# A change to a kernel

A Trainium2 kernel in raw Bass. Each change is traced through the code before it is run; then its result is given, and at the end why.

## The inputs

From the reference program:

~~~python
D_MODEL = 1024
BATCH = 1
SEQ = 256
DEPTH = 1
N_META = 16
N_HEADS = 8
HEAD_DIM = 64
ATTN_WIDTH = N_HEADS * HEAD_DIM
IDX_HEADS = 8
IDX_DIM = 64
TOPK_MAX = 256
Q_BLOCK = 64
CONV_CH = 512
CONV_WIDTH = 31
N_BUCKETS = 32
MAX_DISTANCE = 128
N_EXPERTS = 32
TOP_K_EXPERTS = 4
D_FF = 1024
SWIGLU_LIMIT = 7.0
SWIGLU_ALPHA = 1.702
EPS = 1e-6
IDX_SCALE = (IDX_DIM ** -0.5) * (IDX_HEADS ** -0.5)
COL_Q = ATTN_WIDTH
COL_K = ATTN_WIDTH
COL_V = ATTN_WIDTH
COL_IQ = IDX_HEADS * IDX_DIM
COL_IK = IDX_DIM
COL_IW = IDX_HEADS
COL_GLU = 2 * CONV_CH
COL_GATE = 2 * D_MODEL
SPLIT_POINTS = (COL_Q,
                COL_Q + COL_K,
                COL_Q + COL_K + COL_V,
                COL_Q + COL_K + COL_V + COL_IQ,
                COL_Q + COL_K + COL_V + COL_IQ + COL_IK,
                COL_Q + COL_K + COL_V + COL_IQ + COL_IK + COL_IW,
                COL_Q + COL_K + COL_V + COL_IQ + COL_IK + COL_IW + COL_GLU)
_drawn_inputs = setup_inputs
def setup_inputs(seed: int = 0) -> dict:
    key = jax.random.key(seed)
    ks = jax.random.split(key, 24)
    f32 = jnp.float32
    nrm = lambda k, shape, s: jax.random.normal(k, shape, f32) * s
    return {
        "x": nrm(ks[0], (BATCH, SEQ, D_MODEL), 1.0),
        "meta_tokens": nrm(ks[1], (N_META, D_MODEL), 1.0),
        "rel_bias": nrm(ks[2], (N_BUCKETS, N_HEADS), 0.5),
        "norm_mix": 1.0 + nrm(ks[3], (DEPTH, D_MODEL), 0.02),
        "w_in": nrm(ks[4], (DEPTH, D_MODEL, IN_COLS), D_MODEL ** -0.5),
        "b_gate": nrm(ks[5], (DEPTH, 2 * D_MODEL), 0.1),
        "w_attn_out": nrm(ks[6], (DEPTH, ATTN_WIDTH, D_MODEL), ATTN_WIDTH ** -0.5),
        "conv_w": nrm(ks[7], (DEPTH, CONV_WIDTH, CONV_CH), CONV_WIDTH ** -0.5),
        "conv_b": nrm(ks[8], (DEPTH, CONV_CH), 0.01),
        "conv_ln_g": 1.0 + nrm(ks[9], (DEPTH, CONV_CH), 0.02),
        "conv_ln_b": nrm(ks[10], (DEPTH, CONV_CH), 0.01),
        "w_conv_out": nrm(ks[11], (DEPTH, CONV_CH, D_MODEL), CONV_CH ** -0.5),
        "w_out": nrm(ks[12], (DEPTH, D_MODEL, D_MODEL), D_MODEL ** -0.5),
        "norm_ffn": 1.0 + nrm(ks[13], (DEPTH, D_MODEL), 0.02),
        "w_router": nrm(ks[14], (DEPTH, D_MODEL, N_EXPERTS), D_MODEL ** -0.5),
        "b_router": nrm(ks[15], (DEPTH, N_EXPERTS), 0.01),
        "w_up_gate": nrm(ks[16], (DEPTH, N_EXPERTS, D_MODEL, 2 * D_FF), D_MODEL ** -0.5),
        "b_up_gate": nrm(ks[17], (DEPTH, N_EXPERTS, 2 * D_FF), 0.01),
        "w_down": nrm(ks[18], (DEPTH, N_EXPERTS, D_FF, D_MODEL), D_FF ** -0.5),
        "b_down": nrm(ks[19], (DEPTH, N_EXPERTS, D_MODEL), 0.01),
        "norm_final": 1.0 + nrm(ks[20], (D_MODEL,), 0.02),
    }
def setup_inputs(seed=0):
    import zlib
    import numpy as np
    out = dict(_drawn_inputs(seed))
    spreads = {}
    factors = {'conv_b': 4.287,
     'conv_ln_g': 3.755,
     'conv_ln_b': 8.0,
     'b_router': 3.087,
     'b_up_gate': 8.0,
     'b_down': 8.0,
     'norm_final': 2.952}
    for name, (base, spread) in spreads.items():
        noise = np.random.default_rng([zlib.crc32(name.encode()), seed]).standard_normal(out[name].shape)
        drawn = base * np.exp(spread * noise) if base else spread * noise
        out[name] = __import__('jax').numpy.asarray(drawn.astype(out[name].dtype))
    for name, factor in factors.items():
        out[name] = (out[name] * factor).astype(out[name].dtype)
    return out
~~~

## The kernel

This version passes the check below. Parts that the changes do not touch are left out, as marked.

~~~python
from contextlib import ExitStack
import numpy as np
import concourse.bass as bass
from concourse import mybir
F32 = mybir.dt.float32
I32 = mybir.dt.int32
U32 = mybir.dt.uint32
ALU = mybir.AluOpType
ACT = mybir.ActivationFunctionType
AX_X = mybir.AxisListType.X
P = 128
META = 16
D = 1024
KD = D // P
SEQ = 256
QT = SEQ // P
T = META + SEQ
HEADS = 8
DH = 64
HP = HEADS // 2
TOPK = 64
IDX_SCALE = (64 ** -0.5) * (8 ** -0.5)
CH = 512
CT = CH // P
TAPS = 31
NB = 32
E = 32
FF = 1024
CAP = 64
PASSES = SEQ // CAP
PAIRS = E // 2
EPS = 1e-6
FAR = -1.0e30
TAKEN = -3.0e38
NTOE = 2 * T - 1
C_Q, C_K, C_V, C_IQ, C_IK, C_IW, C_GLU, C_GATE = 0, 512, 1024, 1536, 2048, 2112, 2120, 3144
UNIT_COLS = 256
SLOT = 2048
KEY0 = [0, META, META + P]
KEYN = [META, P, P]
SEEN = [META + P, T]
FRONT = [("in", C_GLU + CH), ("in", C_GLU), ("in", C_GLU + CH + UNIT_COLS), ("in", C_GLU + UNIT_COLS),
# ... lines 43 to 47 left out
NF = len(FRONT)
UP_UNITS, DOWN_UNITS = KD, FF // P
PAIR_UNITS = 2 * UP_UNITS + DOWN_UNITS
BODY_UNITS = 2 * PAIR_UNITS
RING = 12
assert BODY_UNITS % RING == 0
TURNS = BODY_UNITS // RING
V_MIX, V_FFN, V_CB, V_LG, V_LB, V_BG = 0, 8, 16, 20, 24, 28
V_ROWS = 44
def slot_of(u):
    return u % RING
def loads_before(u):
    return u // RING
def layer(nc, x, meta, rel_bias, norm_mix, w_in, b_gate, w_attn_out, conv_w, conv_b, ln_g, ln_b,
          w_conv_out, w_out, norm_ffn, w_router, b_router, w_ug, b_ug, w_down, b_down, norm_final,
          bucket_rows, out):
    with ExitStack() as ctx:
        def sb(name, shape, dt=F32):
            return ctx.enter_context(nc.sbuf_tensor(name, shape, dt))
        def sem(name):
            return ctx.enter_context(nc.semaphore(name))
        ring = sb("ring", [P, RING, SLOT])
# ... lines 70 to 74 left out
        h_scaled = gate_region[:, 0:2 * D].rearrange("p (i n) -> p i n", i=2)
        picked = gate_region[:, 2 * D:4 * D].rearrange("p (b k n) -> p b k n", b=2, k=KD)
# ... lines 77 to 79 left out
        glu_steps = hn_region[:, 0:4 * 512].rearrange("p (i n) -> p i n", i=4)
        iq_region = sb("iq_region", [P, 4 * SEQ + 2 * T])
# ... lines 82 to 84 left out
        pick = iq_region[:, 0:512].rearrange("p (i n) -> p i n", i=QT)[:, :, 0:P]
        give = iq_region[:, 512:1024].rearrange("p (i n) -> p i n", i=QT)[:, :, 0:P]
        give_t = iq_region[:, 1024:1280]
        choose = iq_region[:, 1280:1536].rearrange("p (b n) -> p b n", b=2)
# ... lines 89 to 91 left out
        bu_sb = qk_region[0:E, 0:2 * FF]
        bd_sb = qk_region[0:E, 2 * FF:2 * FF + D]
        prob_region = sb("prob_region", [P, HEADS * (SEEN[0] + SEEN[1])])
# ... lines 95 to 97 left out
        pt_region = sb("pt_region", [P, 3 * HEADS * P])
# ... lines 99 to 104 left out
        v_sb = sb("v_sb", [P, 3, 512])
        glu_region = sb("glu_region", [P, CT * (TAPS - 1 + T)])
        glu = glu_region[:, :].rearrange("p (c t) -> p c t", c=CT)
        y_pair = glu_region[:, 0:D]
        conv_region = sb("conv_region", [P, CT * SEQ])
        conv = conv_region[:, :].rearrange("p (c t) -> p c t", c=CT)
        act_t = conv_region[:, :].rearrange("p (e f n) -> p e f n", e=2, f=8)
        glu_sig = sb("glu_sig", [P, 2, T])
        score = sb("score", [P, QT, T])
        seen_bias = sb("seen_bias", [P, QT, T])
        relu = glu_sig
        ln_rows = glu_region[:, 0:2 * SEQ].rearrange("p (i t) -> p i t", i=2)
        ident = sb("ident", [P, P])
        ones = sb("ones", [P, P])
        mean_w = sb("mean_w", [P, P])
        before = sb("before", [P, P])
        number = sb("number", [P, P])
        eps_col = sb("eps_col", [P, 1])
        vec_rows = pt_region[0:V_ROWS, 1600:1600 + P]
        vec = sb("vec", [P, V_ROWS])
# ... lines 125 to 149 left out
        counts = sb("counts", [P, 8])
        bodies = sb("bodies", [P, 1], I32)
        dram_toe = nc.dram_tensor("toeplitz_rows", (P, HEADS, NTOE), F32, kind="Internal").ap()
        ps = [ctx.enter_context(nc.psum_tensor(f"bank{i}", [P, 512], F32)) for i in range(8)]
        acc = ps[0:4]
        gate_ps, up_ps, t0_ps, t1_ps = ps[4:8]
# ... lines 156 to 164 left out
        slot_loaded = [sem(f"slot{i}_loaded") for i in range(RING)]
        unit_used = sem("unit_used")
# ... lines 167 to 221 left out
        pick_ready = sem("pick_ready")
        gather_ready = sem("gather_ready")
        picked_ready = sem("picked_ready")
        gate_read = sem("gate_read")
        clipped = sem("clipped")
        sig_ready = sem("sig_ready")
        act_ready = sem("act_ready")
        actt_ps_ready = sem("actt_ps_ready")
        actt_ready = sem("actt_ready")
        givet_ps_ready = sem("givet_ps_ready")
        givet_ready = sem("givet_ready")
        y_act = sem("y_act")
        y_dve = sem("y_dve")
        combined = sem("combined")
# ... lines 236 to 249 left out
        tiles += [("gate", i, 13 + i // 2, P * (i % 2)) for i in range(16)]
# ... lines 251 to 253 left out
        NT = len(tiles)
        U_AO, U_CO, U_WO = 21, 23, 25
        def read_by(n):
            if n >= NT:
                return tile_dve, 4 + n - NT + 1
            dve = sum(k == "a" for k, *_ in tiles[:n + 1])
            return (tile_dve, dve) if tiles[n][0] == "a" else (tile_act, n + 1 - dve)
# ... lines 261 to 307 left out
        def _(pool):
# ... lines 309 to 324 left out
            nc.gpsimd.iota(number[:], pattern=[[0, 2], [1, CAP]], base=0, channel_multiplier=0,
# ... lines 326 to 341 left out
        CONSTS = 13
        @block.scalar
        def _(act):
            chain = [0]
            def link(ins):
                chain[0] += 1
                ins.then_inc(act_chain, 1)
                act.wait_ge(act_chain, chain[0])
# ... lines 350 to 434 left out
            def softmax_exp(i):
                act.wait_ge(max_ready, i + 1)
                for h in range(HEADS):
                    nc.scalar.activation(probs[i][:, h, :], probs[i][:, h, :], ACT.Exp,
                                         bias=sneg[:, i, h:h + 1],
                                         accum_out=ssum[:, i, h:h + 1]).then_inc(exp_ready, 1)
# ... lines 441 to 464 left out
            read_tile(first["gate"] + 12)
# ... lines 466 to 504 left out
            with act.Fori(0, n_bodies) as g:
                for b in range(2):
                    def sigmoid(e):
                        act.wait_ge(gate_read, 4 * g + (2 * b + e + 1))
                        act.wait_ge(act_ready, 4 * g + (2 * b + e))
                        nc.scalar.activation(glu_steps[:, 1, :], glu_steps[:, 0, :], ACT.Sigmoid,
                                             scale=1.702).then_inc(sig_ready, 1)
                    def copy_act(e):
                        act.wait_ge(actt_ps_ready, 4 * g + (2 * b + e + 1))
                        nc.scalar.copy(act_t[:, e].rearrange("p (h j) n -> p j h n", h=2),
                                       t0_ps[:, :].rearrange("p (j h n) -> p j h n", j=4, h=2)
                                       ).then_inc(actt_ready, 1)
                    sigmoid(0)
                    copy_act(0)
                    act.wait_ge(givet_ps_ready, 2 * g + (b + 1))
                    nc.scalar.copy(give_t, t1_ps[:, 0:SEQ]).then_inc(givet_ready, 1)
                    sigmoid(1)
                    copy_act(1)
                    act.wait_ge(unit_used, g * BODY_UNITS + (NF + (b + 1) * PAIR_UNITS))
                    nc.scalar.copy(y_pair[:, 0:512], t0_ps[:, :]).then_inc(y_act, 1)
# ... lines 525 to 532 left out
        def _(dve):
            chain = [0]
            def link(ins, behind=0):
                chain[0] += 1
                ins.then_inc(dve_chain, 1)
                if chain[0] > behind:
                    dve.wait_ge(dve_chain, chain[0] - behind)
# ... lines 540 to 598 left out
            def softmax_logits(i):
                w = SEEN[i]
                dve.wait_ge(bias_ready, i + 1)
                for h in range(HEADS):
                    m = QT * HEADS + i * HEADS + h
                    dve.wait_ge(qk_ready, m + 1)
                    nc.vector.scalar_tensor_tensor(
                        out=probs[i][:, h, :], in0=ps[4 + m % 4][:, 0:w], scalar=DH ** -0.5,
                        in1=probs[i][:, h, :], op0=ALU.mult, op1=ALU.add).then_inc(logit_ready, 1)
                dve.wait_ge(logit_ready, HEADS * (i + 1))
                link(nc.vector.tensor_reduce(smax[:, i, :], probs[i], AX_X, ALU.max))
                nc.vector.tensor_scalar(sneg[:, i, :], smax[:, i, :], -1.0, None, ALU.mult).then_inc(max_ready, 1)
            def softmax_scale(i):
                dve.wait_ge(exp_ready, HEADS * (i + 1))
                link(nc.vector.reciprocal(srec[:, i, :], ssum[:, i, :]))
                nc.vector.tensor_tensor(probs[i], probs[i],
                                        srec[:, i, :].unsqueeze(2).broadcast_to([P, HEADS, SEEN[i]]),
                                        ALU.mult).then_inc(prob_ready, 1)
# ... lines 617 to 698 left out
            for q in range(1, PASSES):
                link(nc.vector.tensor_scalar(place[:, :, q * E:(q + 1) * E], place[:, :, 0:E],
                                             -float(q * CAP), None, ALU.add))
            for q in range(PASSES):
                link(nc.vector.tensor_copy(weight[:, :, q * E:(q + 1) * E], combine_w[:]))
            link(nc.vector.tensor_reduce(counts[:, 0:1], ps[5][:, QT * E:(QT + 1) * E], AX_X, ALU.max))
            for q in range(1, PASSES):
                link(nc.vector.tensor_scalar(counts[:, q:q + 1], counts[:, 0:1], float(q * CAP),
                                             float(PAIRS // 2), ALU.is_gt, ALU.mult))
            link(nc.vector.tensor_reduce(counts[:, 4:5], counts[:, 1:PASSES], AX_X, ALU.add))
# ... lines 709 to 712 left out
            def one_hot(pair_expert, b, dst, weighted, last):
                for i in range(QT):
                    for e in range(2):
                        ins = nc.vector.tensor_scalar(
                            dst[:, i, e * CAP:(e + 1) * CAP], number[:, 0:CAP],
                            place[:, i, bass.ds(pair_expert + e, 1)],
                            weight[:, i, bass.ds(pair_expert + e, 1)] if weighted else None,
                            ALU.is_equal, *([ALU.mult] if weighted else []))
                        ins.then_inc(pick_ready, 1)
            def plan_pick(pair_expert, bank, expert_mod):
                one_hot(pair_expert, 0, pick, False, False)
                for e in range(2):
                    nc.vector.tensor_copy(choose[0:E, bank, e * CAP:(e + 1) * CAP],
                                          ident[0:E, bass.ds(expert_mod + e, 1)].broadcast_to([E, CAP])
                                          ).then_inc(pick_ready, 1)
            def copy_picked(bank, value):
                dve.wait_ge(gather_ready, value)
                for q, src in enumerate((t0_ps, t1_ps)):
                    g_ffn = vec[:, V_FFN + 4 * q:V_FFN + 4 * q + 4].unsqueeze(2).broadcast_to([P, 4, P])
                    nc.vector.tensor_tensor(picked[:, bank, 4 * q:4 * q + 4, :],
                                            src[:, :].rearrange("p (k n) -> p k n", k=4), g_ffn,
                                            ALU.mult).then_inc(picked_ready, 1)
            plan_pick(0, 0, 0)
            copy_picked(0, 1)
            n_bodies = dve.value_load(bodies[0:1, 0:1], min_val=PAIRS // 2,
                                      max_val=PASSES * PAIRS // 2)
            with dve.Fori(0, n_bodies) as g:
                for b in range(2):
                    def swiglu(e):
                        dve.wait_ge(unit_used, g * BODY_UNITS + (NF + b * PAIR_UNITS + (e + 1) * UP_UNITS))
                        n = 4 * g + (2 * b + e + 1)
                        nc.vector.tensor_scalar(glu_steps[:, 0, :], gate_ps[:, :], 7.0, None,
                                                ALU.min).then_inc(gate_read, 1)
                        dve.wait_ge(act_ready, n - 1)
                        nc.vector.tensor_scalar(glu_steps[:, 2, :], up_ps[:, :], 7.0, -7.0, ALU.min,
                                                ALU.max).then_inc(clipped, 1)
                        dve.wait_ge(clipped, 2 * n - 1)
                        nc.vector.scalar_tensor_tensor(
                            out=glu_steps[:, 2, :], in0=glu_steps[:, 2, :], scalar=1.0, in1=glu_steps[:, 0, :],
                            op0=ALU.add, op1=ALU.mult).then_inc(clipped, 1)
                        dve.wait_ge(clipped, 2 * n)
                        dve.wait_ge(sig_ready, n)
                        nc.vector.tensor_tensor(glu_steps[:, 3, :], glu_steps[:, 2, :], glu_steps[:, 1, :],
                                                ALU.mult).then_inc(act_ready, 1)
                    one_hot(4 * g + 2 * b, b, give, True, False)
                    plan_pick(4 * g + (2 * b + 2), 1 - b, (4 * g + (2 * b + 2)) % E)
                    swiglu(0)
                    copy_picked(1 - b, 2 * g + (b + 2))
                    swiglu(1)
                    dve.wait_ge(unit_used, g * BODY_UNITS + (NF + (b + 1) * PAIR_UNITS))
                    nc.vector.tensor_copy(y_pair[:, 512:1024], t1_ps[:, :]).then_inc(y_dve, 1)
            dve.wait_ge(combined, n_bodies * 2)
# ... lines 765 to 775 left out
        def _(pe):
# ... lines 777 to 799 left out
            def front_unit(u, n, kk=KD):
                pe.wait_ge(slot_loaded[slot_of(u)], 16 * (loads_before(u) + 1))
                return ring[:, slot_of(u), 0:kk * n].rearrange("p (k n) -> p k n", k=kk)
# ... lines 803 to 961 left out
            def gather():
                for k in range(KD):
                    for i in range(QT):
                        ins = mm((t0_ps, t1_ps)[k // 4][:, (k % 4) * P:(k % 4 + 1) * P],
                                 h_scaled[:, i, k * P:(k + 1) * P], pick[:, i, :],
                                 start=(i == 0), stop=(i == QT - 1))
                ins.then_inc(gather_ready, 1)
            pe.wait_ge(pick_ready, 6)
            gather()
            n_bodies = pe.value_load(bodies[0:1, 0:1], min_val=PAIRS // 2,
                                     max_val=PASSES * PAIRS // 2)
            with pe.Fori(0, n_bodies) as g:
                for b in range(2):
                    def unit(j):
                        u = NF + b * PAIR_UNITS + j
                        pe.wait_ge(slot_loaded[slot_of(u)], g * (16 * TURNS) + 16 * (loads_before(u) + 1))
                        return ring[:, slot_of(u), :]
                    def up(e):
                        if e == 0:
                            pe.wait_ge(picked_ready, 4 * g + (2 * b + 2))
                        pe.wait_ge(clipped, 8 * g + 2 * (2 * b + e))
                        outs = [(gate_ps, 0), (gate_ps, 1), (up_ps, 0), (up_ps, 1)]
                        for c, (bank, half) in enumerate(outs):
                            mm(bank[half * CAP:(half + 1) * CAP, :], choose[0:E, b, e * CAP:(e + 1) * CAP],
                               bu_sb[:, c * 512:(c + 1) * 512], start=True, stop=False)
                        for k in range(UP_UNITS):
                            w = unit(e * UP_UNITS + k)
                            for c, (bank, half) in enumerate(outs):
                                ins = mm(bank[half * CAP:(half + 1) * CAP, :],
                                         picked[:, b, k, e * CAP:(e + 1) * CAP],
                                         w[:, c * 512:(c + 1) * 512], start=False, stop=(k == UP_UNITS - 1))
                            ins.then_inc(unit_used, 1)
                    def transpose_act(e):
                        pe.wait_ge(act_ready, 4 * g + (2 * b + e + 1))
                        for j in range(4):
                            ins = nc.tensor.transpose(t0_ps[:, j * P:(j + 1) * P],
                                                      glu_steps[:, 3, j * P:(j + 1) * P], ident[:])
                        ins.then_inc(actt_ps_ready, 1)
                    up(0)
                    pe.wait_ge(pick_ready, 20 * g + (6 + 10 * (b + 1)))
                    gather()
                    up(1)
                    pe.wait_ge(picked_ready, 4 * g + (2 * b + 4))
                    transpose_act(0)
                    for i in range(QT):
                        ins = nc.tensor.transpose(t1_ps[:, i * P:(i + 1) * P], give[:, i, :], ident[:])
                    ins.then_inc(givet_ps_ready, 1)
                    pe.wait_ge(actt_ready, 4 * g + (2 * b + 1))
                    transpose_act(1)
                    pe.wait_ge(actt_ready, 4 * g + (2 * b + 2))
                    pe.wait_ge(givet_ready, 2 * g + (b + 1))
                    for f in range(DOWN_UNITS):
                        w = unit(2 * UP_UNITS + f)
                        for c, bank in enumerate((t0_ps, t1_ps)):
                            for e in range(2):
                                ins = mm(bank[e * CAP:(e + 1) * CAP, :], act_t[:, e, f, :],
                                         w[:, e * D + c * 512:e * D + (c + 1) * 512],
                                         start=(f == 0), stop=(f == DOWN_UNITS - 1))
                        ins.then_inc(unit_used, 1)
                    pe.wait_ge(y_act, 2 * g + (b + 1))
                    pe.wait_ge(y_dve, 2 * g + (b + 1))
                    for i in range(QT):
                        for c in range(2):
                            ins = mm(acc[2 * i + c][:, :], give_t[:, i * P:(i + 1) * P],
                                     y_pair[:, c * 512:(c + 1) * 512], start=False, stop=False,
                                     skip_group_check=True)
                    ins.then_inc(combined, 1)
def bucket_rows():
    j = np.arange(NTOE)
    dist = T - 1 - j
    n = np.maximum(dist, 0)
    exact = NB // 2
    large = exact + (np.log(np.maximum(n, 1) / exact) / np.log(128 / exact) * (NB - exact)).astype(np.int32)
    bucket = np.where(n < exact, n, np.minimum(large, NB - 1))
    rows = np.zeros((NB + 1, NTOE), np.float32)
    rows[bucket[dist >= 0], j[dist >= 0]] = 1.0
    rows[NB, dist < 0] = FAR
    return rows
def kernel(**inputs):
# ... lines 1041 to 1049 left out
    for name in order:
        v = a[name] if name in whole else a[name][0]
        arrays["in_" + name] = v
        args.append(nc.dram_tensor("in_" + name, v.shape, F32, kind="ExternalInput").ap())
    arrays["in_bucket_rows"] = bucket_rows()
    args.append(nc.dram_tensor("in_bucket_rows", (NB + 1, NTOE), F32, kind="ExternalInput").ap())
    args.append(nc.dram_tensor("out", (SEQ, D), F32, kind="ExternalOutput").ap())
# ... lines 1057 to 1060 left out
~~~

## The check

Each version is built for the chip and then run in the instruction-level simulator with its race detector on. The run must end, and the outputs must be finite and agree with the reference within bounds. A version can fail by a data race, a semaphore race, a deadlock, NaN or inf, wrong values, a read of memory that it has not written, or a refusal by the build. The simulator fills memory that was never written with NaN and refuses most reads of bytes that still belong to an earlier tile.

## Change 1, to the kernel above

~~~diff
--- before.py
+++ after.py
@@ -27,7 +27,8 @@
 E = 32
 FF = 1024
 CAP = 64
-PASSES = SEQ // CAP
+PASS_CAP = 2 * CAP
+PASSES = SEQ // PASS_CAP
 PAIRS = E // 2
 EPS = 1e-6
 FAR = -1.0e30
@@ -82,9 +83,8 @@
         iq = iq_region[:, 0:4 * SEQ].rearrange("p (k t) -> p k t", k=4)
         ik_half = iq_region[:, 4 * SEQ:].rearrange("p (k t) -> p k t", k=2)
         attn = iq_region[:, 0:4 * SEQ].rearrange("p (k t) -> p k t", k=4)
-        pick = iq_region[:, 0:512].rearrange("p (i n) -> p i n", i=QT)[:, :, 0:P]
-        give = iq_region[:, 512:1024].rearrange("p (i n) -> p i n", i=QT)[:, :, 0:P]
-        give_t = iq_region[:, 1024:1280]
+        pick0 = iq_region[:, 0:512].rearrange("p (i n) -> p i n", i=QT)[:, :, 0:P]
+        give0 = iq_region[:, 512:1024].rearrange("p (i n) -> p i n", i=QT)[:, :, 0:P]
         choose = iq_region[:, 1280:1536].rearrange("p (b n) -> p b n", b=2)
         qk_region = sb("qk_region", [P, 4 * SEQ + HEADS * T])
         q_t = qk_region[:, 0:4 * SEQ].rearrange("p (k t) -> p k t", k=4)
@@ -102,17 +102,23 @@
         swish = pt_region[:, 2 * CT * SEQ:3 * CT * SEQ].rearrange("p (c t) -> p c t", c=CT)
         hf = pt_region[:, 0:KD * SEQ].rearrange("p (k t) -> p k t", k=KD)
         gfin = pt_region[:, 2 * D:3 * D]
-        v_sb = sb("v_sb", [P, 3, 512])
+        v_region = sb("v_region", [P, 3 * 512])
+        v_sb = v_region[:, :].rearrange("p (i n) -> p i n", i=3)
         glu_region = sb("glu_region", [P, CT * (TAPS - 1 + T)])
         glu = glu_region[:, :].rearrange("p (c t) -> p c t", c=CT)
-        y_pair = glu_region[:, 0:D]
         conv_region = sb("conv_region", [P, CT * SEQ])
         conv = conv_region[:, :].rearrange("p (c t) -> p c t", c=CT)
-        act_t = conv_region[:, :].rearrange("p (e f n) -> p e f n", e=2, f=8)
+        picked2 = pt_region[:, 0:2 * D].rearrange("p (k n) -> p k n", k=2 * KD)[:, 0:KD, :]
+        act_t = [conv_region[:, :].rearrange("p (e f n) -> p e f n", e=2, f=8),
+                 prob_region[:, 2 * D:3 * D].rearrange("p (e f n) -> p e f n", e=2, f=8)]
+        y_pair = [glu_region[:, 0:D], v_region[:, 0:D]]
         glu_sig = sb("glu_sig", [P, 2, T])
         score = sb("score", [P, QT, T])
         seen_bias = sb("seen_bias", [P, QT, T])
         relu = glu_sig
+        pick = [pick0, seen_bias[:, :, 0:P]]
+        give = [give0, v_region[:, D:D + SEQ].rearrange("p (i n) -> p i n", i=QT)]
+        give_t = [iq_region[:, 1024:1280], v_region[:, D + SEQ:D + 2 * SEQ]]
         ln_rows = glu_region[:, 0:2 * SEQ].rearrange("p (i t) -> p i t", i=2)
         ident = sb("ident", [P, P])
         ones = sb("ones", [P, P])
@@ -148,6 +154,8 @@
         place = sb("place", [P, QT, E * PASSES + 2])
         weight = sb("weight", [P, QT, E * PASSES + 2])
         counts = sb("counts", [P, 8])
+        fuller = sb("fuller", [P, PAIRS])
+        two_blocks = sb("two_blocks", [P, PAIRS * PASSES], I32)
         bodies = sb("bodies", [P, 1], I32)
         dram_toe = nc.dram_tensor("toeplitz_rows", (P, HEADS, NTOE), F32, kind="Internal").ap()
         ps = [ctx.enter_context(nc.psum_tensor(f"bank{i}", [P, 512], F32)) for i in range(8)]
@@ -220,19 +228,20 @@
         ct_ready = sem("ct_ready")
         plan_ready = sem("plan_ready")
         pick_ready = sem("pick_ready")
-        gather_ready = sem("gather_ready")
-        picked_ready = sem("picked_ready")
-        gate_read = sem("gate_read")
-        clipped = sem("clipped")
-        sig_ready = sem("sig_ready")
-        act_ready = sem("act_ready")
-        actt_ps_ready = sem("actt_ps_ready")
-        actt_ready = sem("actt_ready")
-        givet_ps_ready = sem("givet_ps_ready")
-        givet_ready = sem("givet_ready")
-        y_act = sem("y_act")
-        y_dve = sem("y_dve")
-        combined = sem("combined")
+        pick2_ready = sem("pick2_ready")
+        gather_ready = [sem("gather_ready"), sem("gather_ready_2")]
+        picked_ready = [sem("picked_ready"), sem("picked_ready_2")]
+        gate_read = [sem("gate_read"), sem("gate_read_2")]
+        clipped = [sem("clipped"), sem("clipped_2")]
+        sig_ready = [sem("sig_ready"), sem("sig_ready_2")]
+        act_ready = [sem("act_ready"), sem("act_ready_2")]
+        actt_ps_ready = [sem("actt_ps_ready"), sem("actt_ps_ready_2")]
+        actt_ready = [sem("actt_ready"), sem("actt_ready_2")]
+        givet_ps_ready = [sem("givet_ps_ready"), sem("givet_ps_ready_2")]
+        givet_ready = [sem("givet_ready"), sem("givet_ready_2")]
+        y_act = [sem("y_act"), sem("y_act_2")]
+        y_dve = [sem("y_dve"), sem("y_dve_2")]
+        combined = [sem("combined"), sem("combined_2")]
         sum_ready = sem("sum_ready")
         fin_ss = sem("fin_ss")
         fin_root = sem("fin_root")
@@ -322,7 +331,7 @@
                                         compare_op=ALU.is_ge, fill=FAR, base=META + i * P,
                                         pattern=[[-1, T]], channel_multiplier=1).then_inc(pool_done, 1)
             nc.gpsimd.memset(mean_w[:], 1.0 / CH).then_inc(pool_done, 1)
-            nc.gpsimd.iota(number[:], pattern=[[0, 2], [1, CAP]], base=0, channel_multiplier=0,
+            nc.gpsimd.iota(number[:], pattern=[[1, P]], base=0, channel_multiplier=0,
                            allow_small_or_imprecise_dtypes=True).then_inc(pool_done, 1)
             nc.gpsimd.memset(glu[:, :, 0:TAPS - 1], 0.0).then_inc(pool_done, 1)
             pool.wait_ge(pool_done, 7)
@@ -502,26 +511,42 @@
             act.wait_ge(plan_ready, 1)
             n_bodies = act.value_load(bodies[0:1, 0:1], min_val=PAIRS // 2,
                                       max_val=PASSES * PAIRS // 2)
+            for signal in (sig_ready[1], actt_ready[1], givet_ready[1], y_act[1], y_act[0]):
+                act.sem_inc(signal, 1)
+            def pair(g, b, blocks):
+                def sigmoid(e, q):
+                    act.wait_ge(gate_read[q], 4 * g + (2 * b + e + 1 + q))
+                    act.wait_ge(act_ready[0], 4 * g + (2 * b + e + 1 + q))
+                    if q == 0 and (blocks == 2 or e == 0):
+                        act.wait_ge(act_ready[1], 4 * g + (2 * b + e + 1))
+                    nc.scalar.activation(glu_steps[:, 1, :], glu_steps[:, 0, :], ACT.Sigmoid,
+                                         scale=1.702).then_inc(sig_ready[q], 1)
+                def copy_act(e, q):
+                    act.wait_ge(actt_ps_ready[q], 4 * g + (2 * b + e + 1 + q))
+                    nc.scalar.copy(act_t[q][:, e].rearrange("p (h j) n -> p j h n", h=2),
+                                   (gate_ps, t0_ps)[q][:, :].rearrange("p (j h n) -> p j h n", j=4, h=2)
+                                   ).then_inc(actt_ready[q], 1)
+                for e in range(2):
+                    for q in range(blocks):
+                        sigmoid(e, q)
+                        copy_act(e, q)
+                for q in range(blocks):
+                    act.wait_ge(givet_ps_ready[q], 2 * g + (b + 1 + q))
+                    nc.scalar.copy(give_t[q], t1_ps[:, q * SEQ:(q + 1) * SEQ]).then_inc(givet_ready[q], 1)
+                act.wait_ge(unit_used, g * BODY_UNITS + (NF + (b + 1) * PAIR_UNITS))
+                for q in range(blocks):
+                    nc.scalar.copy(y_pair[q][:, 0:512], (t0_ps, gate_ps)[q][:, :]).then_inc(y_act[q], 1)
+                if blocks == 1:
+                    for signal, n in ((sig_ready[1], 2), (actt_ready[1], 2), (givet_ready[1], 1), (y_act[1], 1)):
+                        act.wait_ge(signal, 2 * n * g + (n * b + 1))
+                        act.sem_inc(signal, n)
             with act.Fori(0, n_bodies) as g:
                 for b in range(2):
-                    def sigmoid(e):
-                        act.wait_ge(gate_read, 4 * g + (2 * b + e + 1))
-                        act.wait_ge(act_ready, 4 * g + (2 * b + e))
-                        nc.scalar.activation(glu_steps[:, 1, :], glu_steps[:, 0, :], ACT.Sigmoid,
-                                             scale=1.702).then_inc(sig_ready, 1)
-                    def copy_act(e):
-                        act.wait_ge(actt_ps_ready, 4 * g + (2 * b + e + 1))
-                        nc.scalar.copy(act_t[:, e].rearrange("p (h j) n -> p j h n", h=2),
-                                       t0_ps[:, :].rearrange("p (j h n) -> p j h n", j=4, h=2)
-                                       ).then_inc(actt_ready, 1)
-                    sigmoid(0)
-                    copy_act(0)
-                    act.wait_ge(givet_ps_ready, 2 * g + (b + 1))
-                    nc.scalar.copy(give_t, t1_ps[:, 0:SEQ]).then_inc(givet_ready, 1)
-                    sigmoid(1)
-                    copy_act(1)
-                    act.wait_ge(unit_used, g * BODY_UNITS + (NF + (b + 1) * PAIR_UNITS))
-                    nc.scalar.copy(y_pair[:, 0:512], t0_ps[:, :]).then_inc(y_act, 1)
+                    two = act.value_load(two_blocks[0:1, bass.ds(2 * g + b, 1)], min_val=0, max_val=1)
+                    with act.If(two > 0):
+                        pair(g, b, 2)
+                    with act.Else():
+                        pair(g, b, 1)
             for i in range(QT):
                 act.wait_ge(sum_ready, 2 * i + 2)
                 nc.scalar.activation(h_scaled[:, i, :], h2[:, i, :], ACT.Square,
@@ -698,70 +723,98 @@
             link(nc.vector.tensor_scalar(place[:, :, 0:E], place[:, :, 0:E], -1.0, None, ALU.add))
             for q in range(1, PASSES):
                 link(nc.vector.tensor_scalar(place[:, :, q * E:(q + 1) * E], place[:, :, 0:E],
-                                             -float(q * CAP), None, ALU.add))
+                                             -float(q * PASS_CAP), None, ALU.add))
             for q in range(PASSES):
                 link(nc.vector.tensor_copy(weight[:, :, q * E:(q + 1) * E], combine_w[:]))
-            link(nc.vector.tensor_reduce(counts[:, 0:1], ps[5][:, QT * E:(QT + 1) * E], AX_X, ALU.max))
-            for q in range(1, PASSES):
-                link(nc.vector.tensor_scalar(counts[:, q:q + 1], counts[:, 0:1], float(q * CAP),
-                                             float(PAIRS // 2), ALU.is_gt, ALU.mult))
-            link(nc.vector.tensor_reduce(counts[:, 4:5], counts[:, 1:PASSES], AX_X, ALU.add))
+            per_expert = ps[5][:, QT * E:(QT + 1) * E]
+            link(nc.vector.tensor_reduce(counts[:, 0:1], per_expert, AX_X, ALU.max))
+            link(nc.vector.tensor_scalar(counts[:, 4:5], counts[:, 0:1], float(PASS_CAP),
+                                         float(PAIRS // 2), ALU.is_gt, ALU.mult))
+            link(nc.vector.tensor_reduce(fuller[:], per_expert.rearrange("p (i e) -> p i e", e=2), AX_X, ALU.max))
+            for q in range(PASSES):
+                link(nc.vector.tensor_scalar(two_blocks[:, q * PAIRS:(q + 1) * PAIRS], fuller[:],
+                                             float(q * PASS_CAP + CAP), None, ALU.is_gt))
             link(nc.vector.tensor_scalar(bodies[:], counts[:, 4:5], float(PAIRS // 2), None, ALU.add))
             dve.wait_ge(gfin_loaded, 16)
             nc.vector.memset(counts[:, 6:7], 0.0).then_inc(plan_ready, 1)
             dve.wait_ge(plan_ready, 1)
-            def one_hot(pair_expert, b, dst, weighted, last):
+            def one_hot(pair_expert, q, dst, weighted, signal):
                 for i in range(QT):
                     for e in range(2):
-                        ins = nc.vector.tensor_scalar(
-                            dst[:, i, e * CAP:(e + 1) * CAP], number[:, 0:CAP],
+                        nc.vector.tensor_scalar(
+                            dst[:, i, e * CAP:(e + 1) * CAP], number[:, q * CAP:(q + 1) * CAP],
                             place[:, i, bass.ds(pair_expert + e, 1)],
                             weight[:, i, bass.ds(pair_expert + e, 1)] if weighted else None,
-                            ALU.is_equal, *([ALU.mult] if weighted else []))
-                        ins.then_inc(pick_ready, 1)
+                            ALU.is_equal, *([ALU.mult] if weighted else [])).then_inc(signal, 1)
             def plan_pick(pair_expert, bank, expert_mod):
-                one_hot(pair_expert, 0, pick, False, False)
+                one_hot(pair_expert, 0, pick[0], False, pick_ready)
                 for e in range(2):
                     nc.vector.tensor_copy(choose[0:E, bank, e * CAP:(e + 1) * CAP],
                                           ident[0:E, bass.ds(expert_mod + e, 1)].broadcast_to([E, CAP])
                                           ).then_inc(pick_ready, 1)
-            def copy_picked(bank, value):
-                dve.wait_ge(gather_ready, value)
-                for q, src in enumerate((t0_ps, t1_ps)):
-                    g_ffn = vec[:, V_FFN + 4 * q:V_FFN + 4 * q + 4].unsqueeze(2).broadcast_to([P, 4, P])
-                    nc.vector.tensor_tensor(picked[:, bank, 4 * q:4 * q + 4, :],
+            def copy_picked(dst, q, value):
+                dve.wait_ge(gather_ready[q], value)
+                for j, src in enumerate((t0_ps, t1_ps)):
+                    g_ffn = vec[:, V_FFN + 4 * j:V_FFN + 4 * j + 4].unsqueeze(2).broadcast_to([P, 4, P])
+                    nc.vector.tensor_tensor(dst[:, 4 * j:4 * j + 4, :],
                                             src[:, :].rearrange("p (k n) -> p k n", k=4), g_ffn,
-                                            ALU.mult).then_inc(picked_ready, 1)
+                                            ALU.mult).then_inc(picked_ready[q], 1)
             plan_pick(0, 0, 0)
-            copy_picked(0, 1)
+            copy_picked(picked[:, 0], 0, 1)
+            for signal, n in ((pick2_ready, 1), (picked_ready[1], 1), (gate_read[1], 1), (clipped[0], 2),
+                              (clipped[1], 2), (act_ready[0], 1), (act_ready[1], 1), (y_dve[0], 1), (y_dve[1], 1)):
+                dve.sem_inc(signal, n)
             n_bodies = dve.value_load(bodies[0:1, 0:1], min_val=PAIRS // 2,
                                       max_val=PASSES * PAIRS // 2)
+            def pair(g, b, blocks):
+                def swiglu(e, q):
+                    dve.wait_ge(unit_used, g * BODY_UNITS + (NF + b * PAIR_UNITS + (e + 1) * UP_UNITS))
+                    n = 4 * g + (2 * b + e + 1)
+                    gate, lin = ((gate_ps, up_ps), (t0_ps, t1_ps))[q]
+                    nc.vector.tensor_scalar(glu_steps[:, 0, :], gate[:, :], 7.0, None,
+                                            ALU.min).then_inc(gate_read[q], 1)
+                    dve.wait_ge(act_ready[0], n + (1 if q else 0))
+                    if q == 0 and (blocks == 2 or e == 0):
+                        dve.wait_ge(act_ready[1], n)
+                    nc.vector.tensor_scalar(glu_steps[:, 2, :], lin[:, :], 7.0, -7.0, ALU.min,
+                                            ALU.max).then_inc(clipped[q], 1)
+                    dve.wait_ge(clipped[q], 2 * n + 1)
+                    nc.vector.scalar_tensor_tensor(
+                        out=glu_steps[:, 2, :], in0=glu_steps[:, 2, :], scalar=1.0, in1=glu_steps[:, 0, :],
+                        op0=ALU.add, op1=ALU.mult).then_inc(clipped[q], 1)
+                    dve.wait_ge(clipped[q], 2 * n + 2)
+                    dve.wait_ge(sig_ready[q], n + q)
+                    nc.vector.tensor_tensor(glu_steps[:, 3, :], glu_steps[:, 2, :], glu_steps[:, 1, :],
+                                            ALU.mult).then_inc(act_ready[q], 1)
+                if blocks == 2:
+                    one_hot(4 * g + 2 * b, 1, pick[1], False, pick2_ready)
+                    one_hot(4 * g + 2 * b, 1, give[1], True, pick2_ready)
+                    copy_picked(picked2, 1, 2 * g + (b + 2))
+                one_hot(4 * g + 2 * b, 0, give[0], True, pick_ready)
+                plan_pick(4 * g + (2 * b + 2), 1 - b, (4 * g + (2 * b + 2)) % E)
+                swiglu(0, 0)
+                if blocks == 2:
+                    swiglu(0, 1)
+                copy_picked(picked[:, 1 - b], 0, 2 * g + (b + 2))
+                for q in range(blocks):
+                    swiglu(1, q)
+                dve.wait_ge(unit_used, g * BODY_UNITS + (NF + (b + 1) * PAIR_UNITS))
+                for q in range(blocks):
+                    nc.vector.tensor_copy(y_pair[q][:, 512:1024], (t1_ps, up_ps)[q][:, :]).then_inc(y_dve[q], 1)
+                if blocks == 1:
+                    for signal, n, n0 in ((pick2_ready, 8, 1), (picked_ready[1], 2, 1), (gate_read[1], 2, 1),
+                                          (clipped[1], 4, 2), (act_ready[1], 2, 1), (y_dve[1], 1, 1)):
+                        dve.wait_ge(signal, 2 * n * g + (n * b + n0))
+                        dve.sem_inc(signal, n)
             with dve.Fori(0, n_bodies) as g:
                 for b in range(2):
-                    def swiglu(e):
-                        dve.wait_ge(unit_used, g * BODY_UNITS + (NF + b * PAIR_UNITS + (e + 1) * UP_UNITS))
-                        n = 4 * g + (2 * b + e + 1)
-                        nc.vector.tensor_scalar(glu_steps[:, 0, :], gate_ps[:, :], 7.0, None,
-                                                ALU.min).then_inc(gate_read, 1)
-                        dve.wait_ge(act_ready, n - 1)
-                        nc.vector.tensor_scalar(glu_steps[:, 2, :], up_ps[:, :], 7.0, -7.0, ALU.min,
-                                                ALU.max).then_inc(clipped, 1)
-                        dve.wait_ge(clipped, 2 * n - 1)
-                        nc.vector.scalar_tensor_tensor(
-                            out=glu_steps[:, 2, :], in0=glu_steps[:, 2, :], scalar=1.0, in1=glu_steps[:, 0, :],
-                            op0=ALU.add, op1=ALU.mult).then_inc(clipped, 1)
-                        dve.wait_ge(clipped, 2 * n)
-                        dve.wait_ge(sig_ready, n)
-                        nc.vector.tensor_tensor(glu_steps[:, 3, :], glu_steps[:, 2, :], glu_steps[:, 1, :],
-                                                ALU.mult).then_inc(act_ready, 1)
-                    one_hot(4 * g + 2 * b, b, give, True, False)
-                    plan_pick(4 * g + (2 * b + 2), 1 - b, (4 * g + (2 * b + 2)) % E)
-                    swiglu(0)
-                    copy_picked(1 - b, 2 * g + (b + 2))
-                    swiglu(1)
-                    dve.wait_ge(unit_used, g * BODY_UNITS + (NF + (b + 1) * PAIR_UNITS))
-                    nc.vector.tensor_copy(y_pair[:, 512:1024], t1_ps[:, :]).then_inc(y_dve, 1)
-            dve.wait_ge(combined, n_bodies * 2)
+                    two = dve.value_load(two_blocks[0:1, bass.ds(2 * g + b, 1)], min_val=0, max_val=1)
+                    with dve.If(two > 0):
+                        pair(g, b, 2)
+                    with dve.Else():
+                        pair(g, b, 1)
+            dve.wait_ge(combined[0], n_bodies * 2)
+            dve.wait_ge(combined[1], n_bodies * 2 + 1)
             for i in range(QT):
                 for c in range(2):
                     part = h2[:, i, c * 512:(c + 1) * 512]
@@ -959,73 +1012,114 @@
                 for c in range(2):
                     mm(acc[2 * i + c][:, :], combine_t[:, i * P:(i + 1) * P], bd_sb[:, c * 512:(c + 1) * 512],
                        start=True, stop=False, skip_group_check=True)
-            def gather():
+            def gather(q):
                 for k in range(KD):
                     for i in range(QT):
                         ins = mm((t0_ps, t1_ps)[k // 4][:, (k % 4) * P:(k % 4 + 1) * P],
-                                 h_scaled[:, i, k * P:(k + 1) * P], pick[:, i, :],
+                                 h_scaled[:, i, k * P:(k + 1) * P], pick[q][:, i, :],
                                  start=(i == 0), stop=(i == QT - 1))
-                ins.then_inc(gather_ready, 1)
+                ins.then_inc(gather_ready[q], 1)
             pe.wait_ge(pick_ready, 6)
-            gather()
+            gather(0)
+            for signal in (gather_ready[1], actt_ps_ready[1], givet_ps_ready[1], combined[1]):
+                pe.sem_inc(signal, 1)
             n_bodies = pe.value_load(bodies[0:1, 0:1], min_val=PAIRS // 2,
                                      max_val=PASSES * PAIRS // 2)
+            def pair(g, b, blocks):
+                def unit(j):
+                    u = NF + b * PAIR_UNITS + j
+                    pe.wait_ge(slot_loaded[slot_of(u)], g * (16 * TURNS) + 16 * (loads_before(u) + 1))
+                    return ring[:, slot_of(u), :]
+                def up(e):
+                    pe.wait_ge(clipped[0], 8 * g + (2 * (2 * b + e) + 2))
+                    outs = [(q, c, bank, half) for q in range(blocks)
+                            for c, (bank, half) in enumerate([(((gate_ps, up_ps), (t0_ps, t1_ps))[q][w], half)
+                                                              for w in range(2) for half in range(2)])]
+                    for q, c, bank, half in outs[::-1]:
+                        if e == 1 and (q, c) == (0, 1):
+                            pe.wait_ge(actt_ready[0], 4 * g + (2 * b + 1))
+                        mm(bank[half * CAP:(half + 1) * CAP, :], choose[0:E, b, e * CAP:(e + 1) * CAP],
+                           bu_sb[:, c * 512:(c + 1) * 512], start=True, stop=False)
+                    for k in range(UP_UNITS):
+                        w = unit(e * UP_UNITS + k)
+                        for q, c, bank, half in outs:
+                            tokens = (picked[:, b], picked2)[q]
+                            ins = mm(bank[half * CAP:(half + 1) * CAP, :], tokens[:, k, e * CAP:(e + 1) * CAP],
+                                     w[:, c * 512:(c + 1) * 512], start=False, stop=(k == UP_UNITS - 1))
+                        ins.then_inc(unit_used, 1)
+                def transpose_act(e, q):
+                    pe.wait_ge(act_ready[q], 4 * g + (2 * b + e + 2))
+                    for j in range(4):
+                        ins = nc.tensor.transpose((gate_ps, t0_ps)[q][:, j * P:(j + 1) * P],
+                                                  glu_steps[:, 3, j * P:(j + 1) * P], ident[:])
+                    ins.then_inc(actt_ps_ready[q], 1)
+                for q in range(2):
+                    pe.wait_ge(y_act[q], 2 * g + (b + 1))
+                    pe.wait_ge(y_dve[q], 2 * g + (b + 1))
+                if blocks == 2:
+                    pe.wait_ge(pick2_ready, 16 * g + (8 * b + 9))
+                    gather(1)
+                    pe.wait_ge(picked_ready[1], 4 * g + (2 * b + 3))
+                pe.wait_ge(picked_ready[0], 4 * g + (2 * b + 2))
+                up(0)
+                if blocks == 2:
+                    transpose_act(0, 0)
+                    pe.wait_ge(clipped[1], 8 * g + (4 * b + 4))
+                pe.wait_ge(pick_ready, 20 * g + (6 + 10 * (b + 1)))
+                gather(0)
+                if blocks == 1:
+                    transpose_act(0, 0)
+                else:
+                    pe.wait_ge(picked_ready[0], 4 * g + (2 * b + 4))
+                    transpose_act(0, 1)
+                    pe.wait_ge(actt_ready[1], 4 * g + (2 * b + 2))
+                up(1)
+                if blocks == 2:
+                    transpose_act(1, 0)
+                    pe.wait_ge(clipped[1], 8 * g + (4 * b + 6))
+                else:
+                    pe.wait_ge(picked_ready[0], 4 * g + (2 * b + 4))
+                for q in range(blocks):
+                    for i in range(QT):
+                        ins = nc.tensor.transpose(t1_ps[:, q * SEQ + i * P:q * SEQ + (i + 1) * P],
+                                                  give[q][:, i, :], ident[:])
+                    ins.then_inc(givet_ps_ready[q], 1)
+                transpose_act(1, blocks - 1)
+                for q in range(blocks):
+                    pe.wait_ge(actt_ready[q], 4 * g + (2 * b + 2 + q))
+                for q in range(blocks):
+                    pe.wait_ge(givet_ready[q], 2 * g + (b + 1 + q))
+                for f in range(DOWN_UNITS):
+                    w = unit(2 * UP_UNITS + f)
+                    for q in range(blocks):
+                        for c in range(2):
+                            bank = ((t0_ps, t1_ps), (gate_ps, up_ps))[q][c]
+                            for e in range(2):
+                                ins = mm(bank[e * CAP:(e + 1) * CAP, :], act_t[q][:, e, f, :],
+                                         w[:, e * D + c * 512:e * D + (c + 1) * 512],
+                                         start=(f == 0), stop=(f == DOWN_UNITS - 1))
+                    ins.then_inc(unit_used, 1)
+                for q in range(blocks):
+                    pe.wait_ge(y_act[q], 2 * g + (b + 2))
+                    pe.wait_ge(y_dve[q], 2 * g + (b + 2))
+                    for i in range(QT):
+                        for c in range(2):
+                            ins = mm(acc[2 * i + c][:, :], give_t[q][:, i * P:(i + 1) * P],
+                                     y_pair[q][:, c * 512:(c + 1) * 512], start=False, stop=False,
+                                     skip_group_check=True)
+                    ins.then_inc(combined[q], 1)
+                if blocks == 1:
+                    for signal, n in ((gather_ready[1], 1), (actt_ps_ready[1], 2), (givet_ps_ready[1], 1),
+                                      (combined[1], 1)):
+                        pe.wait_ge(signal, 2 * n * g + (n * b + 1))
+                        pe.sem_inc(signal, n)
             with pe.Fori(0, n_bodies) as g:
                 for b in range(2):
-                    def unit(j):
-                        u = NF + b * PAIR_UNITS + j
-                        pe.wait_ge(slot_loaded[slot_of(u)], g * (16 * TURNS) + 16 * (loads_before(u) + 1))
-                        return ring[:, slot_of(u), :]
-                    def up(e):
-                        if e == 0:
-                            pe.wait_ge(picked_ready, 4 * g + (2 * b + 2))
-                        pe.wait_ge(clipped, 8 * g + 2 * (2 * b + e))
-                        outs = [(gate_ps, 0), (gate_ps, 1), (up_ps, 0), (up_ps, 1)]
-                        for c, (bank, half) in enumerate(outs):
-                            mm(bank[half * CAP:(half + 1) * CAP, :], choose[0:E, b, e * CAP:(e + 1) * CAP],
-                               bu_sb[:, c * 512:(c + 1) * 512], start=True, stop=False)
-                        for k in range(UP_UNITS):
-                            w = unit(e * UP_UNITS + k)
-                            for c, (bank, half) in enumerate(outs):
-                                ins = mm(bank[half * CAP:(half + 1) * CAP, :],
-                                         picked[:, b, k, e * CAP:(e + 1) * CAP],
-                                         w[:, c * 512:(c + 1) * 512], start=False, stop=(k == UP_UNITS - 1))
-                            ins.then_inc(unit_used, 1)
-                    def transpose_act(e):
-                        pe.wait_ge(act_ready, 4 * g + (2 * b + e + 1))
-                        for j in range(4):
-                            ins = nc.tensor.transpose(t0_ps[:, j * P:(j + 1) * P],
-                                                      glu_steps[:, 3, j * P:(j + 1) * P], ident[:])
-                        ins.then_inc(actt_ps_ready, 1)
-                    up(0)
-                    pe.wait_ge(pick_ready, 20 * g + (6 + 10 * (b + 1)))
-                    gather()
-                    up(1)
-                    pe.wait_ge(picked_ready, 4 * g + (2 * b + 4))
-                    transpose_act(0)
-                    for i in range(QT):
-                        ins = nc.tensor.transpose(t1_ps[:, i * P:(i + 1) * P], give[:, i, :], ident[:])
-                    ins.then_inc(givet_ps_ready, 1)
-                    pe.wait_ge(actt_ready, 4 * g + (2 * b + 1))
-                    transpose_act(1)
-                    pe.wait_ge(actt_ready, 4 * g + (2 * b + 2))
-                    pe.wait_ge(givet_ready, 2 * g + (b + 1))
-                    for f in range(DOWN_UNITS):
-                        w = unit(2 * UP_UNITS + f)
-                        for c, bank in enumerate((t0_ps, t1_ps)):
-                            for e in range(2):
-                                ins = mm(bank[e * CAP:(e + 1) * CAP, :], act_t[:, e, f, :],
-                                         w[:, e * D + c * 512:e * D + (c + 1) * 512],
-                                         start=(f == 0), stop=(f == DOWN_UNITS - 1))
-                        ins.then_inc(unit_used, 1)
-                    pe.wait_ge(y_act, 2 * g + (b + 1))
-                    pe.wait_ge(y_dve, 2 * g + (b + 1))
-                    for i in range(QT):
-                        for c in range(2):
-                            ins = mm(acc[2 * i + c][:, :], give_t[:, i * P:(i + 1) * P],
-                                     y_pair[:, c * 512:(c + 1) * 512], start=False, stop=False,
-                                     skip_group_check=True)
-                    ins.then_inc(combined, 1)
+                    two = pe.value_load(two_blocks[0:1, bass.ds(2 * g + b, 1)], min_val=0, max_val=1)
+                    with pe.If(two > 0):
+                        pair(g, b, 2)
+                    with pe.Else():
+                        pair(g, b, 1)
 def bucket_rows():
     j = np.arange(NTOE)
     dist = T - 1 - j
~~~

### Trace

1. Hunks, in order.
   - `PASS_CAP = 2 * CAP` makes `PASSES` 2 instead of 4.
   - `pick`, `give`, `give_t`, `act_t` and `y_pair` become two-entry lists over `iq_region`, `seen_bias`, `v_region`, `conv_region`, `prob_region` and `glu_region`. `picked2` lies in `pt_region`.
   - `fuller` and `two_blocks` are new.
   - Thirteen semaphores become pairs, and `pick2_ready` is new.
   - `number` becomes 0..127.
   - ACT, DVE and PE get `pair(g, b, blocks)` under If/Else, initial `sem_inc` calls, and catch-up `sem_inc` calls in the one-block branch.
   - The plan computes `counts`, `fuller` and `two_blocks`.
   - PE moves the activation transpose to `gate_ps` (block 0) or `t0_ps` (block 1).

2. Space and shapes. `place` and `weight` each go from 2·130 to 2·66 floats, saving 1024 B together. `fuller` adds 64 B and `two_blocks` 128 B, so SBUF shrinks. `v_region` is 1536 wide: y is 0:1024, give 1024:1280, give_t 1280:1536, all disjoint. `prob_region` is 8·(144+272) = 3328 wide, so 2048:3072 fits. `picked2` is columns 0:1024 of 3072, and `gfin` starts at 2048. The aliases defined near `prob_region` and `pt_region` are partly left out, so a clash there cannot be excluded.

3. Plan arithmetic. `bodies` is 8, or 16 if some expert has more than 128 tokens. Body 15, b=1 reads `place` at 4·15+4 = 64 and 65, inside 66 columns. The fill of those two columns is in left-out lines. `two_blocks[q*16+i]` is 1 when the fuller expert of pair i exceeds 128q+64, and 2g+b runs to 31, inside 32. Pass 1 covers 128..255, with block 1 at 192 and up. Since `SEQ` is 256, no token is lost. Do the flags exist before they are read? Each goes through `link`, then `plan_ready`. ACT waits for that, and PE waits `pick_ready` 6, which comes later on DVE. The int32 output of `is_gt` is exactly 0 or 1.

4. Initial values against the first waits (g=0, b=0). PE wants `y_act` and `y_dve` ≥ 1; both indices are initialised. `clipped[0]` ≥ 2 is met by the 2. `picked_ready[0]` ≥ 2 comes from the pre-loop copy. DVE wants `act_ready[0]` ≥ 1 and `act_ready[1]` ≥ 1, both initialised; `clipped[0]` then goes 3, 4, matching 2n+1 and 2n+2. `sig_ready[0]` starts at 0 and wants 1. ACT wants `gate_read[0]` ≥ 1 and `act_ready[0]` ≥ 1. All agree.

5. One-block pair, run through. PE: `up(0)` into `gate_ps`, `up_ps`; `pick_ready` ≥ 16 (6+4+4+2); `gather(0)` into `t0_ps`, `t1_ps`; `act_ready[0]` ≥ 2; transpose into `gate_ps`. DVE has already read the gate bank. `up(1)` waits `clipped[0]` ≥ 4, writes the up bank first, and waits `actt_ready[0]` ≥ 1 at `(q, c) == (0, 1)`. The reversed list reaches c=1 before c=0, both in `gate_ps`, so ACT's copy is over before either write. `picked_ready[0]` ≥ 4 precedes the give transposes into `t1_ps`. ACT copies `t1_ps` only after `copy_act(1, 0)`, which needs the later transpose. Down into `t0_ps`, `t1_ps` waits `actt_ready[0]` ≥ 2 and `givet_ready[0]` ≥ 1. No bank is shared at once.

6. Catch-up in that pair. DVE waits `pick2_ready` ≥ 16g+8b+1 and adds 8. Two pairs give 16 per body. Likewise `clipped[1]` 8g+4b+2 plus 4; `act_ready[1]`, `gate_read[1]`, `picked_ready[1]` 4g+2b+1 plus 2; `y_dve[1]` plus 1. ACT and PE follow the same forms. Could a sequencer increment pass outstanding engine increments on the same semaphore after a two-block pair? Each `sem_inc` is preceded by a wait for the full previous count on the same engine; this closes it. At e=1 the wait on `act_ready[1]` would need a value not yet given, and `if q == 0 and (blocks == 2 or e == 0)` skips it.

7. Two-block start. DVE one-hots raise `pick2_ready` from 1 to 9 and PE waits 9. Does `gather(1)` overwrite `t0_ps` while the pre-loop `copy_picked` still reads it? `dve.sem_inc(y_dve[0])` is only a sequencer increment, and the Trainium skill's page on PSUM warns that such an increment may precede completion. However, 9 needs eight later DVE instructions to complete, and that page calls the VectorE queue strict FIFO. That wording is about the queue, and there `copy_picked` stands ahead of the eight one-hots. The 9 therefore covers the copy. `picked_ready[1]` ≥ 3 is 1+2, before `up(0)` writes the two banks again.

8. Two-block middle. `transpose_act(0, 0)` goes to `gate_ps` after `act_ready[0]` ≥ 2. `clipped[1]` ≥ 4 (2+2) precedes `gather(0)`, so DVE has read `t0_ps` and `t1_ps`. `picked_ready[0]` ≥ 4, then `act_ready[1]` ≥ 2, then the transpose into `t0_ps`. `actt_ready[1]` ≥ 2 precedes `up(1)`. Later `clipped[1]` ≥ 6 precedes the give transposes into `t1_ps`, and `act_ready[1]` ≥ 3 the last one into `t0_ps`. Down waits `actt_ready` 2 and 3, and `givet_ready` 1 and 2, so all four banks are free.

9. Is there a cycle? DVE `swiglu(0, 1)` needs `sig_ready[1]` ≥ 2; ACT gives it after `copy_act(0, 0)`, which needs PE's transpose, which needs only `swiglu(0, 0)`. PE's wait for `clipped[1]` ≥ 4 comes from two DVE instructions before the `sig_ready` wait. `copy_picked` needs `gather(0)`, already issued behind that. For e=1 the same chain holds: `clipped[1]` 6 does not need `sig_ready[1]` 3. PE's next-pair waits on `y_act[q]`, `y_dve[q]` equal the values waited before combining. No cycle.

10. Shared `glu_steps`. Slot 3 is rewritten by `swiglu(0, 1)` only after `sig_ready[1]`, which follows ACT's copy of the earlier transpose, so PE's read is done. Slot 1 is rewritten after `act_ready[0]` ≥ 2. Slot 0 is rewritten after DVE waited both `clipped[q]` and `sig_ready[q]` of the preceding block. Slot 2 waits `act_ready[0]` ≥ n+1, or `act_ready[1]` ≥ n. Closed.

11. Reuse across pairs. DVE ends each pair after `unit_used` reaches the pair's total, so `picked2`, `give` and `choose` have no pending PE reads. `y_pair` is rewritten after the next pair's down units, and `give_t` after its transposes, both behind the combining matmuls in PE's program order, which the Trainium skill's TensorE page says matmuls keep. Ring slots: `unit_used` sits on the last matmul of each unit in both branches, 48 per two-unit pair plan as before. Correction: a pair has 8+8+8 = 24 units, 48 per body, still a multiple of 12. The weight-loading loop is left out, but its counts are unchanged.

12. Tail and operands. `combined[1]` starts at 1 and gains one per pair; the wait is 2·n_bodies+1. `combined[0]` starts at 0. Every PSUM source is read by ACT or DVE, and every PE source is SBUF. The acc banks are untouched elsewhere in `pair`. `value_load` at a register offset, and engine `If`/`Else`, rest on the builder; no printed line shows either refused.

13. Weighing. No count, bank or alias in the printed lines fails. The riskiest new access is the transpose result in `gate_ps` against `up(1)`, closed by `pe.wait_ge(actt_ready[0], 4 * g + (2 * b + 1))`. Remaining doubt is the left-out aliases and the builder's handling of branches. The forecast is a pass.

Verdict before the run: it passes the check (chance of passing: 77 in 100).

### Result

The version passed the check.

## Why change 1 passed

A near version deadlocked:

~~~text
DeadlockException: Deadlock detected!
simulate(): machine quiescent with 9 timeline(s) still parked — deadlock:
  Core 0: ACT waits for PE, PE waits for DVE, DVE waits for ACT.
  The program has branches, so an instruction said to be still to come may never run.
  Core 0: ACT is stuck at I-1358 (TensorCopy, kernel.py:526): actt_ps_ready (Sem191) is 6 and must be >= 7. PE I-3862 (Matmult, kernel.py:1051) adds 1 on each pass of its loop, and PE is stuck in that loop at I-4449; 7 more instructions would add to it.
[cut]
~~~

From that version to this one (the hunks that bear on the fault; one other is left out):

~~~diff
--- before.py
+++ after.py
@@ -525,5 +525,5 @@
                     act.wait_ge(actt_ps_ready[q], 4 * g + (2 * b + e + 1 + q))
                     nc.scalar.copy(act_t[q][:, e].rearrange("p (h j) n -> p j h n", h=2),
-                                   t0_ps[:, :].rearrange("p (j h n) -> p j h n", j=4, h=2)
+                                   (gate_ps, t0_ps)[q][:, :].rearrange("p (j h n) -> p j h n", j=4, h=2)
                                    ).then_inc(actt_ready[q], 1)
                 for e in range(2):
@@ -1036,5 +1036,7 @@
                             for c, (bank, half) in enumerate([(((gate_ps, up_ps), (t0_ps, t1_ps))[q][w], half)
                                                               for w in range(2) for half in range(2)])]
-                    for q, c, bank, half in outs:
+                    for q, c, bank, half in outs[::-1]:
+                        if e == 1 and (q, c) == (0, 1):
+                            pe.wait_ge(actt_ready[0], 4 * g + (2 * b + 1))
                         mm(bank[half * CAP:(half + 1) * CAP, :], choose[0:E, b, e * CAP:(e + 1) * CAP],
                            bu_sb[:, c * 512:(c + 1) * 512], start=True, stop=False)
@@ -1049,5 +1051,5 @@
                     pe.wait_ge(act_ready[q], 4 * g + (2 * b + e + 2))
                     for j in range(4):
-                        ins = nc.tensor.transpose(t0_ps[:, j * P:(j + 1) * P],
+                        ins = nc.tensor.transpose((gate_ps, t0_ps)[q][:, j * P:(j + 1) * P],
                                                   glu_steps[:, 3, j * P:(j + 1) * P], ident[:])
                     ins.then_inc(actt_ps_ready[q], 1)
@@ -1062,16 +1064,20 @@
                 up(0)
                 if blocks == 2:
+                    transpose_act(0, 0)
                     pe.wait_ge(clipped[1], 8 * g + (4 * b + 4))
                 pe.wait_ge(pick_ready, 20 * g + (6 + 10 * (b + 1)))
                 gather(0)
-                pe.wait_ge(picked_ready[0], 4 * g + (2 * b + 4))
-                transpose_act(0, 0)
-                if blocks == 2:
-                    pe.wait_ge(actt_ready[0], 4 * g + (2 * b + 1))
+                if blocks == 1:
+                    transpose_act(0, 0)
+                else:
+                    pe.wait_ge(picked_ready[0], 4 * g + (2 * b + 4))
                     transpose_act(0, 1)
                     pe.wait_ge(actt_ready[1], 4 * g + (2 * b + 2))
                 up(1)
                 if blocks == 2:
+                    transpose_act(1, 0)
                     pe.wait_ge(clipped[1], 8 * g + (4 * b + 6))
+                else:
+                    pe.wait_ge(picked_ready[0], 4 * g + (2 * b + 4))
                 for q in range(blocks):
                     for i in range(QT):
~~~

The order most easily broken is the first transpose of a two-block pair. ACT runs `copy_act(0, 0)` before `sigmoid(0, 1)`, DVE waits `sig_ready[q]` inside `swiglu(0, 1)`, and DVE reaches `copy_picked(picked[:, 1 - b], 0, ...)` only afterwards. So PE must issue `transpose_act(0, 0)` without needing that copy. This version does so straight after `up(0)`, waiting only for `act_ready[0]`. The target `gate_ps` has been read by then, and in `up(1)` the wait on `actt_ready[0]` keeps it intact until ACT has copied.

The near version put `pe.wait_ge(picked_ready[0], 4 * g + (2 * b + 4))` before `transpose_act(0, 0)`, whose target `t0_ps` held the gathered tokens. PE then needed DVE's copy, DVE needed ACT's sigmoid, and ACT needed PE's transpose: the cycle in the message. With `4 * g + (2 * b + e + 1 + q)`, the value 7 is g=1, b=1, e=0, q=0. The three earlier pairs contributed 6. Every two-block pair closes this cycle, so they likely took the one-block branch.

The rule comes from the code: each engine runs its waits in program order. The message confirms the three-way cycle.

The trace in hindsight. The forecast was right. Step 9 decided it: PE's transpose "needs only `swiglu(0, 0)`" is the link the near version lacked.

One statement in step 9 is false: the next-pair waits "equal the values waited before combining". That holds for q below `blocks`. After a one-block pair, q=1 is not waited there; the catch-up `sem_inc` on `y_act[1]` and `y_dve[1]` supplies the value.

Step 10 is incomplete on slot 2. In a one-block pair at e=1, the code skips the wait on `act_ready[1]`, and DVE waits only for `act_ready[0]` ≥ n. That wait is enough, because block 0 was the last to use the slot.

Step 2 left the aliases in unprinted lines open, and step 12 left branches and `value_load` to the builder; the pass settles both for the build and simulator. Steps 3 and 11 rested partly on left-out lines. Step 7's claim that 9 covers the copy is not run on a chip.

To carry over. When a change interleaves two blocks through the same engines, follow each wait through every engine's program order, and check that no transpose waits for a copy placed behind a step needing that transpose's result.
